# Trunk layer with spatial gating, causal convolution and gated projections, 2048 tokens

A Trainium2 kernel in Tile, and a series of changes to it. Each change is traced through the code, then its result is given.

The kernel processes 2048 tokens as two super-blocks of 1024, each split again into two blocks of 512. Most float32 products are made from F32R high and low parts, and many of the large ones use a seven-product block scheme whose operands fill the 28 slots of ring `B`; weights pass through rings `r`, `s` and `w`, results through PSUM rings `ps` and `pq`, and intermediates through DRAM tiles. A list `seq` issues the steps with weights loaded ahead, while `more` feeds the convolution steps in between. Semaphores come from tracked reads and writes of tiles, and `plan.fix_order` chains the instructions of each engine in the order that `schedule` found. `schedule` takes an operation only when its inputs are done and its ring has a slot to give.

## The inputs

The reference program's inputs, by name, type and shape:

~~~text
x: float32 [1, 2048, 1024]
p: float32 [1, 1, 2048, 256]
norm_g: float32 [1, 1024]
w_in: float32 [1, 1024, 8192]
b_in: float32 [1, 8192]
a_ln_g: float32 [1, 1024]
a_ln_b: float32 [1, 1024]
a_ws: float32 [1, 8, 128, 128]
a_bs: float32 [1, 8, 128]
b_conv_w: float32 [1, 31, 1024]
b_conv_b: float32 [1, 1024]
b_gn_g: float32 [1, 1024]
b_gn_b: float32 [1, 1024]
w_pa: float32 [1, 1024, 1024]
w_pb: float32 [1, 1024, 1024]
w_out: float32 [1, 1024, 1024]
ple_norm_g: float32 [1, 1024]
w_ple_gate: float32 [1, 1024, 1024]
w_ple: float32 [1, 256, 1024]
final_g: float32 [1024]
~~~

## The kernel

This version passes the check below.

~~~python
from contextlib import ExitStack
import concourse.bass as bass
import concourse.tile as tile
from concourse import mybir
from concourse._compat import with_exitstack
F32 = mybir.dt.float32
F32R = mybir.dt.float32r
AF = mybir.ActivationFunctionType
ALU = mybir.AluOpType
PSUM = bass.MemoryType.PSUM
P = 128
S = 2048
D = 1024
KT = D // P
TAPS = 31
HALO = TAPS - 1
PLE_K = 2
T = 512
NB = S // T
NT = T // P
RMS_EPS = 1e-6
LN_EPS = 1e-5
LATENCY, SAME = 130.0, {"dve": 60.0, "act": 60.0}
TABLE, DMA_NS, DMA_RATE = 1283.0, 2000.0, 360.0
WINDOW, GRACE, SWITCH = 1500, 50.0, 100
W = 2 * T
NS = S // W
WARM = 12
AHEAD, PACE = 12.0, (0.35, 0.35, 0.2, 0.65, 0.5)
LAG = (600, 600, 600, 600, 1000)
EARLY = 24
BUFS = {"B": 28, "c": 2, "d": 4, "w": 7, "r": 4, "s": 4, "a": 7, "n": 4}
ORDER = "G0 A0 z0 A1 G1 a0 b0 A2 z1 G2 a1 b1 A3 z2 G3 a2 b2 z3 a3 b3".split()
ORDER = [(o[0], int(o[1])) for o in ORDER]
PARTS = ("T1", "B11", "B22", "B21", "T2", "T3", "T4")
ALL = slice(0, T)
class Plan:
    def __init__(self, tc):
        self.tc = tc
        self.ops = []
        self.seen = {}
        self.rings = {}
        self.far = set()
        self.lag = 0
        self.rank = []
    def add(self, engine, ns, ins, out, *ins_, also=(), table=None):
        me, wait, tiles = len(self.ops), set(), set()
        aps = [(a, False) for a in ins_ if hasattr(a, "offset")] + [(a, True) for a in (out, *also)]
        for a, writes in aps:
            if a.space not in (bass.MemoryType.SB, PSUM) and a.name not in self.far:
                continue
            row = a.ap[0][0]
            first = a.offset % row
            last = first + sum(step * (n - 1) for step, n in a.ap[1:])
            past = self.seen.get(a.name)
            if past is None:
                past = self.seen[a.name] = []
                t = a.tensor
                self.rings.setdefault(t.tag, (t.tag_meta.bufs, []))[1].append(a.name)
            tiles.add(a.name)
            whole = a.space == PSUM
            over = [op for f, l, op, w in past if (w or writes) and (whole or (f <= last and first <= l))]
            wait.update(over)
            if writes:
                past[:] = [p for p in past if not (first <= p[0] and p[1] <= last)]
            past.append((first, last, me, writes))
        wait.discard(me)
        self.ops.append((engine, ns, ins, wait, tiles, table))
        self.rank.append(me + self.lag)
    def fix_order(self):
        ops, seq = self.ops, self.schedule()
        last = {}
        for i in seq:
            engine, many = ops[i][0], ops[i][2]
            for ins in many if isinstance(many, list) else [many]:
                if engine in last:
                    info = mybir.DependencyInfo(mybir.DependencyClass.NoSync, mybir.DependencyReason.DATA)
                    self.tc.add_manual_dep(ins.ins, last[engine], info, reason="plan")
                last[engine] = ins.ins.name
    def schedule(self):
        ops, rank = self.ops, self.rank
        n = len(ops)
        by_rank = sorted(range(n), key=lambda i: rank[i])
        users = [[] for _ in range(n)]
        left = [len(op[3]) for op in ops]
        for i, op in enumerate(ops):
            for p in op[3]:
                users[p].append(i)
        ring_of = {t: tag for tag, (_, ts) in self.rings.items() for t in ts}
        place = {t: k for _, ts in self.rings.values() for k, t in enumerate(ts)}
        uses = {}
        for op in ops:
            for t in op[4]:
                uses[t] = uses.get(t, 0) + 1
        opened = {tag: 0 for tag in self.rings}
        freed = {tag: [] for tag in self.rings}
        begun, last_use = set(), {}
        done = [0.0] * n
        cand = {e: set() for e in ("pe", "dve", "act", "dma")}
        ready = [0.0] * n
        for i in range(n):
            if not left[i]:
                cand[ops[i][0]].add(i)
        free = dict.fromkeys(cand, 0.0)
        table, order, oldest, gone = None, [], 0, [False] * n
        def slot(i):
            at = 0.0
            for t in ops[i][4]:
                if t in begun:
                    continue
                tag = ring_of[t]
                bufs = self.rings[tag][0]
                k = place[t]
                if opened[tag] != k:
                    return None
                if k >= bufs:
                    if len(freed[tag]) <= k - bufs:
                        return None
                    at = max(at, sorted(freed[tag])[k - bufs])
            return at
        while len(order) < n:
            while gone[by_rank[oldest]]:
                oldest += 1
            best = None
            for e, c in cand.items():
                picks = []
                for i in c:
                    if rank[i] > rank[by_rank[oldest]] + WINDOW:
                        continue
                    at = slot(i)
                    if at is not None:
                        picks.append((max(free[e], ready[i], at), i))
                if not picks:
                    continue
                t0 = min(picks)[0]
                near = [(t, i) for t, i in picks if t <= t0 + GRACE]
                start, i = min(near, key=lambda p: rank[p[1]] + (0 if ops[p[1]][5] in (None, table) else SWITCH))
                if best is None or start < best[0]:
                    best = (start, e, i)
            start, e, i = best
            ns = ops[i][1]
            if ops[i][5] not in (None, table) or isinstance(ops[i][2], list) and len(ops[i][2]) > 1:
                table = ops[i][5]
                ns += TABLE
            free[e] = start + ns
            done[i] = start + ns + (DMA_NS if e == "dma" else 0.0)
            cand[e].remove(i)
            gone[i] = True
            order.append(i)
            for t in ops[i][4]:
                if t not in begun:
                    begun.add(t)
                    opened[ring_of[t]] += 1
                uses[t] -= 1
                last_use[t] = max(last_use.get(t, 0.0), done[i] + LATENCY)
                if not uses[t]:
                    freed[ring_of[t]].append(last_use[t])
            for u in users[i]:
                same = ops[u][0] == e
                ready[u] = max(ready[u], done[i] + (SAME.get(e, 0.0) if same else LATENCY))
                left[u] -= 1
                if not left[u]:
                    cand[ops[u][0]].add(u)
        return order
class Sup:
    def __init__(self, s):
        self.s = s
        self.tok = slice(s * W, (s + 1) * W)
        self.at, self.raw, self.bv = {}, None, {}
        self.gu, self.sz, self.sg, self.hc = {}, {}, {}, {}
class Block:
    def __init__(self, i):
        self.i, self.s, self.h = i, i // 2, slice(i % 2 * T, i % 2 * T + T)
        self.tok = slice(i * T, (i + 1) * T)
        self.r = None
@with_exitstack
def hybrid_trunk_kernel(
    ctx, tc, x, xT, pT, w_s, w_v, w_pa, w_pb, w_pb2, w_out, w_pg, w_ple, wsT, bs, vecs, b_in, b_v, conv_w, consts, outT
):
    nc = tc.nc
    pe = nc.tensor
    cst = ctx.enter_context(tc.tile_pool(name="cst", bufs=1))
    sb = ctx.enter_context(tc.tile_pool(name="sb", bufs=1))
    psp = ctx.enter_context(tc.tile_pool(name="psp", bufs=1, space=PSUM))
    far = ctx.enter_context(tc.tile_pool(name="far", bufs=1, space=bass.MemoryType.DRAM))
    plan = Plan(tc)
    def tt(out, a, b, op):
        plan.add("dve", out.free_size() / 0.96 + 152, nc.vector.tensor_tensor(out, a, b, op), out, a, b)
    def stt(out, a, s, b, op0, op1):
        ins = nc.vector.scalar_tensor_tensor(out, a, s, b, op0, op1)
        plan.add("dve", out.free_size() / 0.96 + (152 if isinstance(s, float) else 211), ins, out, a, s, b)
    def ts(out, a, s0, s1, op0, op1=ALU.bypass):
        ins = nc.vector.tensor_scalar(out, a, s0, s1, op0, op1)
        plan.add("dve", out.free_size() / (0.96 if a.space == PSUM or out.free_size() < 256 else 1.92) + 170, ins, out, a, s0, s1)
    def ac(out, a, func, **kw):
        both = func == AF.Ln
        load = [nc.scalar.preload_act_table_set("natural_log_exp_and_others")] if both else []
        ins = nc.scalar.copy(out, a) if func == AF.Copy and not kw else nc.scalar.activation(out, a, func, **kw)
        table = None if func in (AF.Copy, AF.Identity, AF.Square) else AF.Ln if func == AF.Exp else func
        ns = out.free_size() / 1.2 + (163 if a.space == PSUM else 195) + 97 * sum(not isinstance(v, float) for v in kw.values())
        extra = [kw["accum_out"]] if "accum_out" in kw else []
        plan.add("act", ns, load + [ins], out, a, kw.get("bias"), kw.get("scale"), also=extra, table=table)
    def mm(out, lhsT, rhs, start, stop, **kw):
        n = rhs.free_size() / 2.4
        ns = 4 * n + 9 if rhs.dtype == F32 else n + 13.5
        plan.add("pe", ns, pe.matmul(out, lhsT=lhsT, rhs=rhs, start=start, stop=stop, **kw), out, lhsT, rhs)
    def words(a):
        return a.bitcast(F32) if a.dtype == F32R else a
    def dma(out, a):
        ns = 4 * P * out.free_size() / DMA_RATE
        plan.add("dma", ns, nc.sync.dma_start(words(out), words(a)), out, a)
    def memset(out, value):
        plan.add("dve", out.free_size() / 1.92 + 129, nc.vector.memset(out, value), out)
    def ring(tag, shape, dt=F32):
        return sb.tile([P, *shape], dt, name=tag, tag=tag, bufs=BUFS[tag])
    def work(dt=F32):
        return ring("a", [T], dt)
    class Tiles(list):
        pass
    def slots(n, dt=F32R):
        four = [[ring("B", [2, T], dt) for _ in range(n)] for _ in range(KT // 2)]
        out = []
        for i in range(n):
            out.append(Tiles(four[k // 2][i][:, k % 2, :] for k in range(KT)))
            out[i].tiles = [f[i] for f in four]
        return out
    def psum(tag="ps", bufs=6):
        return psp.tile([P, T], F32, name=tag, tag=tag, bufs=bufs)
    def dram(name, shape):
        t = far.tile([P, *shape], F32, name=name, tag=name)
        plan.far.add(t.name if hasattr(t, "name") else t[:].name)
        return t
    zero = work(F32R)
    memset(words(zero), 0.0)
    for _ in range(WARM):
        ps = psum()
        mm(ps, zero[:, :P], zero, True, True)
    eps = cst.tile([P, 2], F32, name="eps")
    memset(eps[:, 0:1], RMS_EPS)
    memset(eps[:, 1:2], LN_EPS)
    vec = cst.tile([P, 8, KT], F32, name="vec")
    g_x, g_aln, b_aln, b_cv, g_gn, b_gn, g_pl, g_fi = (vec[:, i, :] for i in range(8))
    half = cst.tile([P, 3, KT], F32, name="half")
    con = cst.tile([P, 2, P], F32, name="con")
    ident, o1024 = con[:, 0, :], con[:, 1, :]
    conr = cst.tile([P, 2, P], F32R, name="conr")
    centre, o128 = conr[:, 0, :], conr[:, 1, :]
    bi = cst.tile([P, 64], F32, name="bi")
    ws = cst.tile([P, KT, P], F32, name="ws")
    bt = cst.tile([P, KT, P], F32, name="bt")
    cw = cst.tile([P, KT, TAPS], F32, name="cw")
    shapes = {"xs": [3, 2 * NT], "bst": [2 * NT, 2, 6], "mv": [2 * NT, 2], "vs": [3, 2 * NT]}
    small = {k: cst.tile([P, *v], F32, name=k) for k, v in shapes.items()}
    def load_vectors():
        dma(vec, vecs)
    def load_constants():
        for i, g in enumerate((g_pl, g_fi)):
            ts(half[:, i, :], g, -0.5, None, ALU.mult)
        ts(half[:, 2, :], b_aln, float(D), None, ALU.mult)
        dma(con, consts[:, 0:2, :])
    def load_more_constants():
        con2 = work()[:, : 2 * P].rearrange("p (c i) -> p c i", i=P)
        dma(con2, consts[:, 2:4, :])
        ac(conr, con2, AF.Copy)
        dma(bi, b_in)
        dma(cw, conv_w)
        none = work()[:, : KT * HALO].rearrange("p (g i) -> p g i", i=HALO)
        memset(none, 0.0)
        dma(glu[:, :, :HALO], none)
    def setup_mixer():
        dma(ws, wsT)
        dma(bt, bs.partition_broadcast(P))
        memset(ws[64:128, :, 0:64], 0.0)
        for c in range(2):
            ps = psum()
            mm(ps, o1024, ws[:, 4 * c : 4 * c + 4, :], True, True)
            pv = ps.rearrange("p (g i) -> p g i", i=P)
            for j in range(4):
                g = 4 * c + j
                stt(bt[:, g, :], pv[:, j, :], half[:, 2, g : g + 1], bt[:, g, :], ALU.mult, ALU.add)
    kept_w = {}
    ple = dram("ple", [KT, S])
    part_a = dram("part_a", [KT, S])
    glu = dram("glu", [KT, HALO + S])
    far_of = [{k: dram(f"{k}{s}", [KT, W]) for k in ("V", "ya", "yb", "ga", "gb", "zb")} for s in range(NS)]
    far_of[1]["ybsum"] = dram("ybsum", [KT // 2, 4, T])
    far_of[1]["m"] = dram("m", [KT, W])
    def split(hi, lo, src):
        ac(hi, src, AF.Copy)
        tt(lo, src, words(hi), ALU.subtract)
    def load_w(w, n, keep=False, stay=False, use=True):
        shape = list(w.shape[1:])[1:]
        if stay:
            hi, lo = (ring("B", [2, T], F32R).rearrange("p c (k i) -> p (c k) i", i=P) for _ in range(2))
        else:
            hi, lo = ring("w", shape, F32R), ring("w", shape, F32R)
        kept = kept_w.get((w.name, n))
        if kept and use:
            for t, d in zip((hi, lo), kept):
                dma(t, d)
            return hi, lo
        raw = ring("r", shape)
        dma(raw, w[n])
        split(hi, lo, raw)
        if keep:
            kept = kept_w[w.name, n] = [dram(f"{w.name}_{n}{p}", shape) for p in "hl"]
            for t, d in zip((hi, lo), kept):
                dma(d, t)
        return hi, lo
    def load_units(s, w, pairs, keep=True):
        got = [[] for _ in pairs]
        if (w.name, pairs[0], 0) in kept_w:
            for i in range(7):
                for n, g in zip(pairs, got):
                    g.append(ring("w", [2, KT // 2, P], F32R))
                    dma(g[i], kept_w[w.name, n, i])
            return got
        src = []
        for n in pairs:
            raw = [ring("r", [2, T]) for _ in range(2)]
            for i in range(2):
                dma(raw[i], w[n, i].rearrange("p (c i) -> p c i", i=T))
            a21, a11, a22, a12 = raw[0][:, 0, :], raw[0][:, 1, :], raw[1][:, 0, :], raw[1][:, 1, :]
            src.append({"a21": a21, "a11": a11, "a22": a22, "a12": a12})
        def total(out, a, b):
            for q in src:
                q[out] = ring("s", [T])
                tt(q[out], q[a], q[b], ALU.add)
        total("s1", "a21", "a22")
        total("s2", "a11", "s1")
        for i, name in enumerate(("s1", "a11", "s4", "a12", "s2", "s3", "a22")):
            if name == "s4":
                total("s4", "a12", "s2")
            if name == "s3":
                total("s3", "a11", "a21")
            for n, q, g in zip(pairs, src, got):
                t = ring("w", [2, KT // 2, P], F32R)
                flat = t.rearrange("p c k i -> p c (k i)")
                split(flat[:, 0, :], flat[:, 1, :], q[name])
                g.append(t)
                if keep:
                    d = kept_w[w.name, n, i] = dram(f"{w.name}{n}_{i}", [2, KT // 2, P])
                    dma(d, t)
        return got
    def product(w, xh, xl, h=ALL):
        hi, lo = w
        ps = psum()[:, h]
        most = list(range(KT - 2))
        order = [(a, k) for k in most for a in "hm"] + [("l", k) for k in most] + [(a, k) for k in (KT - 2, KT - 1) for a in "hml"]
        for j, (a, k) in enumerate(order):
            mm(ps, (lo if a == "l" else hi)[:, k, :], (xl if a == "m" else xh)[k][:, h], j == 0, j == 3 * KT - 1)
        return ps
    def part(ps, w, x, start):
        n = KT // 2
        order = [(a, k) for k in range(n) for a in "hm"] + [("l", k) for k in range(n)]
        for j, (a, k) in enumerate(order):
            wk, xk = w[:, int(a == "l"), k, :], x[int(a == "m")][k]
            mm(ps, wk, xk, start and j == 0, j == 3 * n - 1, skip_group_check=True)
    def parts_of_unit(w, X):
        s1, a11, s4, a12, s2, s3, a22 = w
        e = psum()
        part(e, s1, X["T1"], True)
        p5 = work()
        ac(p5, e, AF.Copy, scale=-1.0)
        yield
        a = psum()
        part(a, a11, X["B11"], True)
        b = psum()
        ac(b, a, AF.Copy, scale=-1.0)
        yield
        part(e, s4, X["B22"], False)
        yield
        part(a, a12, X["B21"], False)
        yield
        part(b, s2, X["T2"], False)
        u2 = work()
        ac(u2, b, AF.Copy)
        tt(u2, e, u2, ALU.subtract)
        yield
        part(b, s3, X["T3"], False)
        tt(p5, b, p5, ALU.add)
        yield
        part(b, a22, X["T4"], False)
        return {(0, 0): a, (0, 1): u2, (1, 0): b, (1, 1): p5}
    def units(ws, X):
        todo, out = [parts_of_unit(w, X) for w in ws], {}
        while len(out) < len(ws):
            for i, u in enumerate(todo):
                try:
                    next(u)
                except StopIteration as end:
                    out[i] = end.value
        return [out[i] for i in range(len(ws))]
    def unit(w, X):
        return units([w], X)[0]
    def activated(got, func, n0):
        out = {}
        for (q, h), src in got.items():
            dst = src if src.space != PSUM else work()
            ac(dst, src, func, bias=bi[:, n0 + q : n0 + q + 1])
            out[q, h] = dst
        return out
    def rsqrt(v, e, out, h=ALL, t=None, y=None):
        if t is None:
            t, y = work()[:, h], work()[:, h]
        ac(t, v, AF.Ln, bias=eps[:, e : e + 1])
        ac(y, t, AF.Exp, scale=-0.5)
        ac(t, y, AF.Square)
        stt(t, v, (RMS_EPS, LN_EPS)[e], t, ALU.add, ALU.mult)
        stt(out, t, 3.0, y, ALU.subtract, ALU.mult)
    def rsqrt_small(v, e, out, tmp):
        ac(tmp, v, AF.Ln, bias=eps[:, e : e + 1])
        ac(out, tmp, AF.Exp, scale=-0.5)
        tt(tmp, out, out, ALU.mult)
        stt(tmp, v, (RMS_EPS, LN_EPS)[e], tmp, ALU.add, ALU.mult)
        stt(out, tmp, 3.0, out, ALU.subtract, ALU.mult)
        ts(out, out, -0.5, None, ALU.mult)
    def add_square(acc, src, first, sq):
        if first:
            ac(acc, src, AF.Square)
            return
        ac(sq, src, AF.Square)
        tt(acc, acc, sq, ALU.add)
    def p_split(i):
        b = blocks[i]
        b.ph, b.pl = (ring("d", [PLE_K, T], F32R) for _ in range(2))
        for k in range(PLE_K):
            p = work()
            dma(p, pT[:, k, b.tok])
            split(b.ph[:, k, :], b.pl[:, k, :], p)
    def st_ple(i, c, w):
        hi, lo = w
        b = blocks[i]
        for j in range(4):
            ps = psum()
            for k in range(PLE_K):
                wh, wl = hi[:, 2 * j + k, :], lo[:, 2 * j + k, :]
                mm(ps, wh, b.ph[:, k, :], k == 0, False)
                mm(ps, wh, b.pl[:, k, :], False, False)
                mm(ps, wl, b.ph[:, k, :], False, k == PLE_K - 1)
            t = work()
            ac(t, ps, AF.Copy)
            dma(ple[:, 4 * c + j, b.tok], t)
    def x_square(b, t):
        b.xs = small["xs"]
        xt = ring("r", [D])
        dma(xt, x[b.s * W + t * P : b.s * W + (t + 1) * P, :])
        ac(xt, xt, AF.Square, accum_out=b.xs[:, 0, t : t + 1])
    def x_rms(b, h):
        c = slice(h * NT, h * NT + NT)
        v, r, tmp = (b.xs[:, i, c] for i in range(3))
        ts(v, v, 1.0 / D, None, ALU.mult)
        rsqrt_small(v, 0, r, tmp)
    def x_spread(b, h):
        if h == 1:
            b.rx = ring("r", [2, T])
        ps, dg = psum(), work()
        for t in range(NT):
            r = b.xs[:, 1, h * NT + t : h * NT + t + 1]
            ts(dg[:, t * P : (t + 1) * P], ident, r, float(D), ALU.mult, ALU.mult)
        mm(ps, o1024, dg, True, True)
        ac(b.rx[:, h, :], ps, AF.Copy)
    def put(b, name, k, src):
        hi, lo = b.at[name]
        split(hi[k], lo[k], src)
    def x_raw(b, k):
        if k == 0:
            b.raw = slots(2)
        hi, lo = b.raw
        for kt in (k, 4 + k):
            xt = work()
            dma(xt, xT[:, kt, b.tok.start + T : b.tok.stop])
            ac(hi[kt], xt, AF.Copy, scale=g_x[:, kt : kt + 1])
            stt(lo[kt], xt, g_x[:, kt : kt + 1], words(hi[kt]), ALU.mult, ALU.subtract)
    def x_quarters(b, k):
        names = ("B11", "B21", "T1", "T2", "T3", "T4", "B22")
        for n in names:
            if k % 2 == 0:
                two = [ring("B", [2, T], F32R) for _ in range(2)]
                for hl, t in zip(b.at.setdefault(n, ([], [])), two):
                    hl.extend(t[:, i, :] for i in range(2))
        x1, x2 = (ring("r", [2, T]) for _ in range(2))
        for xt, kt in ((x1, k), (x2, 4 + k)):
            dma(xt, xT[:, kt, b.tok].rearrange("p (c i) -> p c i", i=T))
            stt(xt, xt, g_x[:, kt : kt + 1], b.rx, ALU.mult, ALU.mult)
        b11, b12, b21, b22 = x1[:, 0, :], x1[:, 1, :], x2[:, 0, :], x2[:, 1, :]
        put(b, "B11", k, b11)
        put(b, "B21", k, b21)
        tt(b11, b11, b12, ALU.subtract)
        put(b, "T1", k, b11)
        tt(b11, b22, b11, ALU.add)
        put(b, "T2", k, b11)
        tt(b12, b12, b22, ALU.subtract)
        put(b, "T3", k, b12)
        tt(b21, b21, b11, ALU.subtract)
        put(b, "T4", k, b21)
        put(b, "B22", k, b22)
    def st_v(b, h, j, w):
        c, kk = divmod(j, 4)
        hi, lo = w
        if kk == 0:
            b.vps, b.bst = [psum() for _ in range(NT)], small["bst"]
            if h == 1:
                b.bv[c] = ring("s", [T])
                dma(b.bv[c], b_v[c * T : (c + 1) * T].partition_broadcast(P))
        for k in range(2):
            kt = kk + 4 * k
            two = [x[kt] for x in b.raw] if h == 1 else [x[kk] for x in b.at[f"B{k + 1}1"]]
            for t in range(NT):
                hs, ls = (a[:, t * P : (t + 1) * P] for a in two)
                mm(b.vps[t], hs, hi[:, k, :], kt == 0, False)
                mm(b.vps[t], ls, hi[:, k, :], False, False)
                mm(b.vps[t], hs, lo[:, k, :], False, kt == KT - 1)
        if kk == 3:
            for t in range(NT):
                v = work()
                if h == 1:
                    r = b.xs[:, 1, h * NT + t : h * NT + t + 1]
                    stt(v, b.vps[t], r, b.bv[c], ALU.mult, ALU.add)
                else:
                    tt(v, b.vps[t], b.bv[c], ALU.add)
                ac(v, v, AF.Gelu_apprx_tanh)
                st = b.bst[:, h * NT + t, c, :]
                plan.add("dve", 682, nc.vector.bn_stats(st, v), st, v)
                dma(far_of[b.s]["V"][:, h * NT + t, c * T : (c + 1) * T], v)
    def v_rms(b):
        b.mv = mv = small["mv"]
        b.vs = s = small["vs"]
        for t in range(2 * NT):
            plan.add("dve", 80, nc.vector.bn_aggr(mv[:, t, :], b.bst[:, t]), mv[:, t, :], b.bst[:, t])
        ts(s[:, 0, :], mv[:, :, 1], 1.0, None, ALU.mult)
        rsqrt_small(s[:, 0, :], 1, s[:, 1, :], s[:, 2, :])
        stt(s[:, 2, :], mv[:, :, 0], -1.0, s[:, 1, :], ALU.mult, ALU.mult)
    def v_group(b, g):
        v = ring("r", [2 * NT, P])
        dma(v, far_of[b.s]["V"][:, :, g * P : (g + 1) * P])
        for t in range(2 * NT):
            ac(v[:, t, :], v[:, t, :], AF.Identity, scale=b.vs[:, 1, t : t + 1], bias=b.vs[:, 2, t : t + 1])
        return v
    def put_y(y, b, name, g, h):
        dma(far_of[b.s][name][:, g, h * T : (h + 1) * T], y)
    def st_u(b, j, w):
        b.gu[j] = activated(unit(w, b.at), AF.Gelu_apprx_tanh, 2 * j)
    def st_za(b, j, w):
        vs = [v_group(b, 2 * j + q) for q in range(2)]
        sz = activated(unit(w, b.at), AF.Silu, 16 + 2 * j)
        gu = b.gu.pop(j)
        for (q, h), z in sz.items():
            g = 2 * j + q
            pm = psum()
            for t in range(NT):
                mm(pm[:, t * P : (t + 1) * P], vs[q][:, h * NT + t, :], ws[:, g, :], t == 0, True, skip_group_check=True)
            u = gu[q, h]
            tt(z, z, u, ALU.mult)
            y3, p3 = (a.rearrange("p (t i) -> p t i", i=P) for a in (u, pm))
            stt(y3, p3, g_aln[:, g : g + 1], bt[:, g : g + 1, :].broadcast_to([P, NT, P]), ALU.mult, ALU.add)
            tt(u, u, z, ALU.mult)
            put_y(u, b, "ya", g, h)
    def st_keep(b, j, w, func, n0, name):
        keep_unit(b, j, unit(w, b.at), func, n0, name)
    def keep_unit(b, j, got, func, n0, name):
        for (q, h), t in activated(got, func, n0 + 2 * j).items():
            dma(far_of[b.s][name][:, 2 * j + q, h * T : (h + 1) * T], t)
        done.add((name, b.s, j))
    def st_gate(b, j, w):
        b.sg[j] = activated(unit(w, b.at), AF.Sigmoid, 32 + 2 * j)
    def st_ab(b, j, w):
        got, sg = unit(w, b.at), b.sg.pop(j)
        for (q, h), src in got.items():
            g = 2 * j + q
            t = sg[q, h]
            stt(t, src, bi[:, 24 + g : 25 + g], t, ALU.add, ALU.mult)
            at = HALO + b.s * W + h * T
            dma(glu[:, g, at : at + T], t)
        for q in range(2):
            conv(b, 2 * j + q)
    behind = []
    done = {None}
    def more(n=10**6):
        for i in range(n):
            if not behind or behind[0][1] not in done:
                return i
            behind.pop(0)[0]()
        return n
    def conv(b, g):
        a, hcs = [], []
        def load():
            hc = ring("c", [HALO + W])
            hcs.append(hc)
            dma(hc, glu[:, g, b.s * W : b.s * W + W + HALO])
        def tap(j):
            def go():
                plan.lag = LAG[pace.now]
                if j == 0:
                    a.extend(ring("d", [W]) for _ in range(2))
                src, dst, s = hcs[0][:, j : j + W], a[j % 2], cw[:, g, j : j + 1]
                if j == 0:
                    ac(dst, src, AF.Identity, bias=b_cv[:, g : g + 1], scale=s)
                elif j == 1:
                    ac(dst, src, AF.Copy, scale=s)
                else:
                    stt(dst, src, s, dst, ALU.mult, ALU.add)
                plan.lag = 0
            return go
        def mean():
            tt(a[0], a[0], a[1], ALU.add)
        def centred(h):
            c, sq = (t[:, h * T : (h + 1) * T] for t in a)
            hi, lo = ring("n", [T], F32R), ring("n", [T], F32R)
            split(hi, lo, c)
            xc = centred.xc = psum("pq", 2)
            mm(xc, centre, hi, True, False)
            mm(xc, centre, lo, False, True)
            ac(sq, xc, AF.Square)
            hi, lo = ring("n", [T], F32R), ring("n", [T], F32R)
            split(hi, lo, sq)
            var = centred.var = psum("pq", 2)
            mm(var, o128, hi, True, False)
            mm(var, o128, lo, False, True)
        def sums():
            plan.lag = LAG[pace.now]
            y_sums(b, "yb", g - KT // 2)
            plan.lag = 0
        def finish_b(h):
            y, t = (t[:, h * T : (h + 1) * T] for t in a)
            rsqrt(centred.var, 1, y, t=t, y=y)
            stt(y, centred.xc, -0.5, y, ALU.mult, ALU.mult)
            ac(y, y, AF.Silu, bias=b_gn[:, g : g + 1], scale=g_gn[:, g : g + 1])
            z = ring("n", [T])
            dma(z, far_of[b.s]["zb"][:, g, h * T : (h + 1) * T])
            tt(z, y, z, ALU.mult)
            put_y(z, b, "yb", g, h)
        behind.insert(max(0, len(behind) - EARLY), (load, None))
        behind.extend([(f, None) for f in [tap(j) for j in range(TAPS)] + [mean]])
        for h in range(2):
            behind.extend([(lambda h=h: centred(h), None), (lambda h=h: finish_b(h), ("zb", b.s, g // 2))])
        if b.s and g >= KT // 2:
            behind.append((sums, None))
    def y_sums(b, name, k):
        x1, x2 = (ring("d", [2, T]) for _ in range(2))
        for t, kt in ((x1, k), (x2, 4 + k)):
            dma(t, far_of[b.s][name][:, kt, :].rearrange("p (c i) -> p c i", i=T))
        b11, b12, b21, b22 = x1[:, 0, :], x1[:, 1, :], x2[:, 0, :], x2[:, 1, :]
        tt(b11, b11, b12, ALU.subtract)
        tt(b12, b12, b22, ALU.subtract)
        tt(b22, b22, b11, ALU.add)
        tt(b21, b21, b22, ALU.subtract)
        for i, t in enumerate((x1, x2)):
            dma(far_of[b.s][name + "sum"][:, k, 2 * i : 2 * i + 2, :], t)
    def split_load(hi, lo, src):
        t = ring("d", [2, T])
        dma(t, src)
        split(hi, lo, t)
    def y_part(b, name, part):
        b.y = {} if not hasattr(b, "y") else b.y
        sums = {"T1": 0, "T3": 1, "T4": 2, "T2": 3}
        for k in (0, 2):
            if part in sums:
                src = far_of[b.s][name + "sum"][:, k : k + 2, sums[part], :]
            else:
                kt, h = 4 * (part[1] == "2") + k, T * (part[2] == "2")
                src = far_of[b.s][name][:, kt : kt + 2, h : h + T]
            two = [ring("B", [2, T], F32R) for _ in range(2)]
            split_load(*two, src)
            for hl, t in zip(b.y.setdefault((name, part), ([], [])), two):
                hl.extend(t[:, i, :] for i in range(2))
    def y_parts(b, name):
        for p in PARTS:
            y_part(b, name, p)
    def found(b, name):
        return {p: b.y[name, p] for p in PARTS}
    def gate_tile(b, name, n):
        t = work()
        dma(t, far_of[b.s][name][:, n, b.h])
        return t
    def y_load(b, name):
        b.y = {} if not hasattr(b, "y") else b.y
        b.y[name] = hi, lo = slots(2)
        for k in range(KT):
            t = work()
            dma(t, far_of[b.s][name][:, k, b.h])
            split(hi[k], lo[k], t)
    def st_pa(b, n, w):
        t = gate_tile(b, "ga", n)
        tt(t, product(w, *b.y["ya"]), t, ALU.mult)
        dma(part_a[:, n, b.tok], t)
    def m_load(b):
        b.mh, b.ml = slots(2)
        for k in (0, 2, 4):
            split_load(b.mh.tiles[k // 2], b.ml.tiles[k // 2], far_of[b.s]["m"][:, k : k + 2, b.h])
    def st_pb(b, n, w):
        if n == 0:
            b.mh, b.ml = slots(2)
        t, m = gate_tile(b, "gb", n), work()
        dma(m, part_a[:, n, b.tok])
        tt(t, product(w, *b.y["yb"]), t, ALU.mult)
        tt(t, m, t, ALU.add)
        split(b.mh[n], b.ml[n], t)
    def st_pb2(b, js, ws):
        for j, got in zip(js, units(ws, found(b, "yb"))):
            for q, h in ((0, 1), (1, 1), (0, 0), (1, 0)):
                src, n, i = got[q, h], 2 * j + q, blocks[2 * b.s + h]
                t, m = gate_tile(i, "gb", n), work()
                dma(m, part_a[:, n, i.tok])
                tt(t, src, t, ALU.mult)
                tt(t, m, t, ALU.add)
                if n < 6:
                    dma(far_of[b.s]["m"][:, n, i.h], t)
                else:
                    split(i.mh[n], i.ml[n], t)
    def st_out(b, n, w, h=ALL, first=None):
        first = n == 0 if first is None else first
        xt = work()[:, h]
        dma(xt, xT[:, n, b.i * T + h.start : b.i * T + h.stop])
        if first and h.start == 0:
            (b.X,) = slots(1, F32)
            b.xnh, b.xnl = slots(2)
            b.ss, b.r = ring("s", [T]), None
        x1 = b.X[n][:, h]
        tt(x1, product(w, b.mh, b.ml, h), xt, ALU.add)
        add_square(b.ss[:, h], x1, first, xt)
    def rms(b, h=ALL):
        if b.r is None:
            b.r = ring("s", [T])
        ps = psum()[:, h]
        mm(ps, o1024, b.ss[:, h], True, True)
        rsqrt(ps, 0, b.r[:, h], h)
    def x1_norm(b, k, h=ALL):
        t = work()[:, h]
        stt(t, b.X[k][:, h], half[:, 0, k : k + 1], b.r[:, h], ALU.mult, ALU.mult)
        split(b.xnh[k][:, h], b.xnl[k][:, h], t)
    def st_pgate(b, n, w, h=ALL, p=None):
        first = n == 0
        if p is None:
            p = work()
            dma(p, ple[:, n, b.tok])
        s = work()[:, h]
        ac(s, product(w, b.xnh, b.xnl, h), AF.Sigmoid)
        x2 = b.X[n][:, h]
        tt(s, s, p, ALU.mult)
        tt(x2, x2, s, ALU.add)
        add_square(b.ss[:, h], x2, first, s)
    def finish(b, k, h=ALL):
        o = b.X[k][:, h]
        stt(o, o, half[:, 1, k : k + 1], b.r[:, h], ALU.mult, ALU.mult)
        if k % 2:
            dma(outT[:, k - 1 : k + 1, b.i * T + h.start : b.i * T + h.stop], b.X.tiles[k // 2][:, :, h])
    blocks = [Block(i) for i in range(NB)]
    sups = [Sup(s) for s in range(NS)]
    seq = []
    def do(f, *a):
        seq.append((0.0, None, lambda w: f(*a)))
    def std(w, n, f, *a):
        b = a[0]
        late = w in (w_out, w_pg)
        keep, use = late and b.i == 0, not (late and b.s)
        seq.append((5.5, lambda: load_w(w, n, keep, use=use), lambda got: f(*a, got)))
    def two(b, n0, j, f, *more):
        seq.append((19.1, lambda: load_units(b.s, w_s, [n0 // 2 + j])[0], lambda got: f(b, j, got, *more)))
    def pair(load, run):
        seq.append((19.1, load, run))
        seq.append((19.1, None, lambda w: None))
    def mix(products, rest):
        n = len(products) - 2
        for j, p in enumerate(products):
            std(*p)
            for r in rest[max(0, j - 1) * len(rest) // n : j * len(rest) // n]:
                do(*r)
    def v_items(b, h):
        return [(w_v, j, st_v, b, h, j) for j in range(8)]
    def ple_of(i, c, w):
        if w:
            ple_w[c] = w
        st_ple(i, c, ple_w[c])
    ple_w = {}
    def front(b, first, then):
        def G(j):
            two(b, 32, j, st_gate)
            two(b, 24, j, st_ab)
        def A(j):
            two(b, 0, j, st_u)
            two(b, 16, j, st_za)
        def zb(j):
            two(b, 40, j, st_keep, AF.Silu, 40, "zb")
        def ga(j):
            two(b, 48, j, st_keep, AF.Sigmoid, 48, "ga")
        def gb(j):
            two(b, 56, j, st_keep, AF.Sigmoid, 56, "gb")
        square = [(x_square, b, t) for t in range(2 * NT)]
        rms, spread = ([(f, b, h) for h in range(2)] for f in (x_rms, x_spread))
        quarters = [(x_quarters, b, k) for k in range(4)]
        if first:
            beside = [square[4:6], square[6:], rms[1:], [], square[:2] + spread[1:], square[2:4], rms[:1] + [(p_split, 0)], [(p_split, 1)]]
            for j, v in enumerate(v_items(b, 1)):
                if j < 4:
                    do(x_raw, b, j)
                if j == 1:
                    do(load_constants)
                std(*v)
                for e in beside[j]:
                    do(*e)
            do(load_more_constants)
            for j in range(2 * NB):
                i, c = divmod(j, 2)
                seq.append((5.5, (lambda c=c: load_w(w_ple, c)) if i == 0 else None, lambda got, i=i, c=c: ple_of(i, c, got)))
                if j == 0:
                    do(*spread[0])
                if c:
                    do(*quarters[i])
                    if i + 2 < NB:
                        do(p_split, i + 2)
            for j in range(8):
                seq.append((5.5, lambda j=j: load_w(w_v, j, True), lambda got, j=j: st_v(b, 0, j, got)))
            do(setup_mixer)
        else:
            for j, v in enumerate(v_items(b, 1)):
                std(*v)
                if j == 0:
                    do(*spread[0])
                if j >= 4:
                    do(*quarters[j - 4])
            mix(v_items(b, 0), [])
        do(v_rms, b)
        if not first:
            do(pace, 3)
        for f, j in ORDER:
            if (f, j) == ORDER[-1]:
                do(*then)
            dict(G=G, A=A, z=zb, a=ga, b=gb)[f](j)
    def part_a_of(s, rest):
        both = blocks[2 * s : 2 * s + 2]
        for j in range(KT):
            us = 11.0
            seq.append((us, lambda j=j: load_w(w_pa, j), lambda got, j=j: [st_pa(i, j, got) for i in both]))
            for r in rest[j * len(rest) // KT : (j + 1) * len(rest) // KT]:
                do(*r)
    def back(s, then):
        b, i1, i0 = sups[s], *blocks[2 * s : 2 * s + 2]
        if s == 0:
            i0, i1 = i1, i0
            for n in range(KT):
                std(w_pb, n, st_pb, i0, n)
                if n == 4:
                    do(y_load, i1, "yb")
            for n in range(KT):
                std(w_pb, n, st_pb, i1, n)
        else:
            pair(lambda: load_units(s, w_pb2, [0, 1], False), lambda ws: st_pb2(b, [0, 1], ws))
            for j in (2, 3):
                if j == 3:
                    do(m_load, i0)
                    do(m_load, i1)
                seq.append((19.1, lambda j=j: load_units(s, w_pb2, [j], False), lambda ws, j=j: st_pb2(b, [j], ws)))
        for n in range(KT):
            std(w_out, n, st_out, i0, n)
        mix([(w_out, n, st_out, i1, n) for n in range(KT)], [(rms, i0)] + [(x1_norm, i0, k) for k in range(KT)])
        mix([(w_pg, n, st_pgate, i0, n) for n in range(KT)], [(rms, i1)] + [(x1_norm, i1, k) for k in range(KT)])
        rest = [(rms, i0)] + [(finish, i0, k) for k in range(KT)]
        if then:
            mix([(w_pg, n, st_pgate, i1, n) for n in range(KT)], rest[:5] + then[:1] + rest[5:] + then[1:])
            return [(rms, i1)] + [(finish, i1, k) for k in range(KT)]
        held = {}
        def last(n, h):
            def run(w):
                held[n] = w or held[n]
                if n % 2 == 0 and w:
                    held["p"] = ring("d", [2, T])
                    dma(held["p"], ple[:, n : n + 2, i1.tok])
                p = held.setdefault((n, "p"), held["p"][:, n % 2, :])
                st_pgate(i1, n, held[n], h, p[:, h])
            return run
        halves = [slice(0, T // 2), slice(T // 2, T)]
        for n in range(KT):
            seq.append((2.9, lambda n=n: load_w(w_pg, n, stay=n < 6, use=False), last(n, halves[0])))
            if n == 2:
                do(rms, i0)
        rest = [(finish, i0, k) for k in range(KT)]
        rest[4:4] = [(rms, i1, halves[0])]
        for n in range(KT):
            seq.append((2.9, None, last(n, halves[1])))
            for r in rest[n * len(rest) // KT : (n + 1) * len(rest) // KT]:
                do(*r)
        do(rms, i1, halves[1])
        for h in halves:
            for k in range(KT):
                do(finish, i1, k, h)
    def y_both(s, name):
        for i in blocks[2 * s : 2 * s + 2]:
            y_load(i, name)
    def pace(i):
        pace.now = i
    pace(0)
    do(load_vectors)
    front(sups[0], True, (y_both, 0, "ya"))
    b = sups[1]
    early = [(x_square, b, t) for t in (4, 5, 6, 7)] + [(x_rms, b, 1)] + [(x_raw, b, k) for k in range(4)]
    do(pace, 1)
    part_a_of(0, early + [(x_square, b, t) for t in range(4)] + [(x_rms, b, 0), (x_spread, b, 1)])
    do(pace, 2)
    front(sups[1], False, (y_load, blocks[0], "yb"))
    do(pace, 4)
    part_a_of(1, back(0, [(y_load, i, "ya") for i in blocks[2:]]))
    seq.append((0.0, None, lambda w: more()))
    do(y_parts, sups[1], "yb")
    back(1, [])
    got, ahead, at = {}, 0, 0.0
    due = 0.0
    for j, (us, load, run) in enumerate(seq):
        while ahead < len(seq) and (ahead <= j or at < (AHEAD if j > 12 else 6.0)):
            n, ld, _ = seq[ahead]
            if callable(ld):
                got[ahead] = ld()
            elif ld == "same":
                got[ahead] = next(got[k] for k in range(ahead - 1, -1, -1) if k in got)
            at += n
            ahead += 1
        run(got.get(j))
        at -= us
        due += us * PACE[pace.now]
        due -= more(int(due))
        if not behind:
            due = 0.0
    plan.fix_order()
def kernel(**inputs):
    import numpy as np
    import concourse.bacc as bacc
    from concourse.bass_utils import run_bass_kernel_spmd
    def arr(name):
        return np.asarray(inputs[name])
    def wtiles(w):
        k, n = w.shape
        return w.reshape(k // P, P, n // P, P).transpose(2, 1, 0, 3)
    def cols(v):
        return v.reshape(-1, P).T
    x = arr("x")[0]
    p = arr("p")[0, 0]
    w_in = arr("w_in")[0]
    names = ["norm_g", "a_ln_g", "a_ln_b", "b_conv_b", "b_gn_g", "b_gn_b", "ple_norm_g"]
    eye = np.eye(P, dtype=np.float32)
    one = np.ones((P, P), np.float32)
    def pairs(w):
        n = w.shape[1] // P // 2
        w = w.reshape(2, 4, P, n, 2, P).transpose(3, 0, 2, 4, 1, 5)[:, :, :, ::-1]
        return w.reshape(n, 2, P, D)
    arrays = {
        "x": x,
        "xT": x.reshape(S, KT, P).transpose(2, 1, 0),
        "pT": p.reshape(S, PLE_K, P).transpose(2, 1, 0),
        "w_s": pairs(w_in),
        "w_v": w_in[:, D : 2 * D].reshape(2, 4, P, 2, 512).transpose(3, 1, 2, 0, 4).reshape(8, P, 2, 512),
        "w_pa": wtiles(arr("w_pa")[0]),
        "w_pb": wtiles(arr("w_pb")[0]),
        "w_pb2": pairs(arr("w_pb")[0]),
        "w_out": wtiles(arr("w_out")[0]),
        "w_pg": wtiles(arr("w_ple_gate")[0]),
        "w_ple": arr("w_ple")[0].reshape(2, P, 2, 4, P).transpose(2, 1, 3, 0, 4).reshape(2, P, 8, P),
        "wsT": arr("a_ws")[0].transpose(2, 0, 1),
        "bs": arr("a_bs")[0],
        "vecs": np.stack([cols(arr(n)[0]) for n in names] + [cols(arr("final_g"))], axis=1),
        "b_in": cols(arr("b_in")[0]),
        "b_v": arr("b_in")[0, D : 2 * D],
        "conv_w": arr("b_conv_w")[0].reshape(TAPS, KT, P).transpose(2, 1, 0),
        "consts": np.stack([eye, one / D, eye - one / P, one / P], axis=1),
    }
    arrays = {k: np.ascontiguousarray(v) for k, v in arrays.items()}
    nc = bacc.Bacc("TRN2", target_bir_lowering=False, num_devices=1, dynamic_dma_scratch_size=1024)
    args = [
        nc.dram_tensor(k, v.shape, mybir.dt.from_np(v.dtype), kind="ExternalInput").ap() for k, v in arrays.items()
    ]
    args.append(nc.dram_tensor("outT", (P, KT, S), F32, kind="ExternalOutput").ap())
    with tile.TileContext(nc) as tc:
        hybrid_trunk_kernel(tc, *args)
    r = run_bass_kernel_spmd(nc, [arrays], core_ids=[0])
    return r.results[0]["outT"].transpose(2, 1, 0).reshape(1, S, D)
~~~

## The check

Each version is built for the chip and then run in the instruction-level simulator with its race detector on. The run must end, and the outputs must be finite and agree with the reference within bounds. A version can fail by a data race (a PSUM bank conflict among them), a semaphore race, a deadlock, NaN or inf, wrong values, a read of memory that it has not written, or a refusal by the build. The simulator fills memory that was never written with NaN and refuses most reads of bytes that still belong to an earlier tile. Tile gives a tile its slot at its first write; tiles of one tag take their slots in the order in which the code first writes them, while other ready work may be reordered; a deadlock over slots is found when the kernel is built.

## Change 1, to the kernel above

~~~diff
--- before.py
+++ after.py
@@ -175,7 +175,7 @@
         self.r = None
 @with_exitstack
 def hybrid_trunk_kernel(
-    ctx, tc, x, xT, pT, w_s, w_v, w_pa, w_pb, w_pb2, w_out, w_pg, w_ple, wsT, bs, vecs, b_in, b_v, conv_w, consts, outT
+    ctx, tc, x, xT, pT, w_s, w_v, w_pa, w_pa2, w_pb, w_pb2, w_out, w_pg, w_ple, wsT, bs, vecs, b_in, b_v, conv_w, consts, outT
 ):
     nc = tc.nc
     pe = nc.tensor
@@ -283,7 +283,8 @@
     part_a = dram("part_a", [KT, S])
     glu = dram("glu", [KT, HALO + S])
     far_of = [{k: dram(f"{k}{s}", [KT, W]) for k in ("V", "ya", "yb", "ga", "gb", "zb")} for s in range(NS)]
-    far_of[1]["ybsum"] = dram("ybsum", [KT // 2, 4, T])
+    for k in ("ya", "yb"):
+        far_of[1][k + "sum"] = dram(k + "sum", [KT // 2, 4, T])
     far_of[1]["m"] = dram("m", [KT, W])
     def split(hi, lo, src):
         ac(hi, src, AF.Copy)
@@ -454,7 +455,7 @@
     def x_spread(b, h):
         if h == 1:
             b.rx = ring("r", [2, T])
-        ps, dg = psum(), work()
+        ps, dg = psum("pq", 2), work()
         for t in range(NT):
             r = b.xs[:, 1, h * NT + t : h * NT + t + 1]
             ts(dg[:, t * P : (t + 1) * P], ident, r, float(D), ALU.mult, ALU.mult)
@@ -684,6 +685,13 @@
         t = gate_tile(b, "ga", n)
         tt(t, product(w, *b.y["ya"]), t, ALU.mult)
         dma(part_a[:, n, b.tok], t)
+    def st_pa2(b, js, ws):
+        for j, got in zip(js, units(ws, found(b, "ya"))):
+            for (q, h), src in got.items():
+                n, i = 2 * j + q, blocks[2 * b.s + h]
+                t = gate_tile(i, "ga", n)
+                tt(t, src, t, ALU.mult)
+                dma(part_a[:, n, i.tok], t)
     def m_load(b):
         b.mh, b.ml = slots(2)
         for k in (0, 2, 4):
@@ -719,10 +727,10 @@
         x1 = b.X[n][:, h]
         tt(x1, product(w, b.mh, b.ml, h), xt, ALU.add)
         add_square(b.ss[:, h], x1, first, xt)
-    def rms(b, h=ALL):
+    def rms(b, h=ALL, bank=("ps", 6)):
         if b.r is None:
             b.r = ring("s", [T])
-        ps = psum()[:, h]
+        ps = psum(*bank)[:, h]
         mm(ps, o1024, b.ss[:, h], True, True)
         rsqrt(ps, 0, b.r[:, h], h)
     def x1_norm(b, k, h=ALL):
@@ -790,7 +798,7 @@
         rms, spread = ([(f, b, h) for h in range(2)] for f in (x_rms, x_spread))
         quarters = [(x_quarters, b, k) for k in range(4)]
         if first:
-            beside = [square[4:6], square[6:], rms[1:], [], square[:2] + spread[1:], square[2:4], rms[:1] + [(p_split, 0)], [(p_split, 1)]]
+            beside = [[], square[4:6], square[6:] + rms[1:], [], square[:2] + spread[1:], square[2:4], rms[:1] + [(p_split, 0)], [(p_split, 1)]]
             for j, v in enumerate(v_items(b, 1)):
                 if j < 4:
                     do(x_raw, b, j)
@@ -803,7 +811,7 @@
             for j in range(2 * NB):
                 i, c = divmod(j, 2)
                 seq.append((5.5, (lambda c=c: load_w(w_ple, c)) if i == 0 else None, lambda got, i=i, c=c: ple_of(i, c, got)))
-                if j == 0:
+                if j == 1:
                     do(*spread[0])
                 if c:
                     do(*quarters[i])
@@ -827,6 +835,9 @@
             if (f, j) == ORDER[-1]:
                 do(*then)
             dict(G=G, A=A, z=zb, a=ga, b=gb)[f](j)
+            if not first and (f, j) in (("z", 1), ("z", 2)):
+                do(y_sums, b, "ya", 2 * j - 2)
+                do(y_sums, b, "ya", 2 * j - 1)
     def part_a_of(s, rest):
         both = blocks[2 * s : 2 * s + 2]
         for j in range(KT):
@@ -834,6 +845,14 @@
             seq.append((us, lambda j=j: load_w(w_pa, j), lambda got, j=j: [st_pa(i, j, got) for i in both]))
             for r in rest[j * len(rest) // KT : (j + 1) * len(rest) // KT]:
                 do(*r)
+    def part_a_of2(b, rest0, rest1):
+        for js, rest in (([0, 1], rest0), ([2, 3], rest1)):
+            for r in rest:
+                do(*r)
+            if js[0] == 0:
+                pair(lambda js=js: load_units(b.s, w_pa2, js, False), lambda ws, js=js: st_pa2(b, js, ws))
+            else:
+                pair(lambda js=js: load_units(b.s, w_pa2, js, False), lambda ws, js=js: st_pa2(b, js, ws))
     def back(s, then):
         b, i1, i0 = sups[s], *blocks[2 * s : 2 * s + 2]
         if s == 0:
@@ -857,8 +876,8 @@
         mix([(w_pg, n, st_pgate, i0, n) for n in range(KT)], [(rms, i1)] + [(x1_norm, i1, k) for k in range(KT)])
         rest = [(rms, i0)] + [(finish, i0, k) for k in range(KT)]
         if then:
-            mix([(w_pg, n, st_pgate, i1, n) for n in range(KT)], rest[:5] + then[:1] + rest[5:] + then[1:])
-            return [(rms, i1)] + [(finish, i1, k) for k in range(KT)]
+            mix([(w_pg, n, st_pgate, i1, n) for n in range(KT)], then[:3] + rest + then[3:4])
+            return [(rms, i1, ALL, ("pq", 2))] + [(finish, i1, k) for k in range(KT)] + then[4:]
         held = {}
         def last(n, h):
             def run(w):
@@ -899,14 +918,13 @@
     do(pace, 2)
     front(sups[1], False, (y_load, blocks[0], "yb"))
     do(pace, 4)
-    part_a_of(1, back(0, [(y_load, i, "ya") for i in blocks[2:]]))
-    seq.append((0.0, None, lambda w: more()))
-    do(y_parts, sups[1], "yb")
+    rest = back(0, [(y_part, sups[1], "ya", p) for p in PARTS])
+    part_a_of2(sups[1], rest, [(lambda: more(),), (y_parts, sups[1], "yb")])
     back(1, [])
     got, ahead, at = {}, 0, 0.0
     due = 0.0
     for j, (us, load, run) in enumerate(seq):
-        while ahead < len(seq) and (ahead <= j or at < (AHEAD if j > 12 else 6.0)):
+        while ahead < len(seq) and (ahead <= j or at < (AHEAD if j > 12 else 5.0)):
             n, ld, _ = seq[ahead]
             if callable(ld):
                 got[ahead] = ld()
@@ -949,6 +967,7 @@
         "w_s": pairs(w_in),
         "w_v": w_in[:, D : 2 * D].reshape(2, 4, P, 2, 512).transpose(3, 1, 2, 0, 4).reshape(8, P, 2, 512),
         "w_pa": wtiles(arr("w_pa")[0]),
+        "w_pa2": pairs(arr("w_pa")[0]),
         "w_pb": wtiles(arr("w_pb")[0]),
         "w_pb2": pairs(arr("w_pb")[0]),
         "w_out": wtiles(arr("w_out")[0]),
~~~

The second super-block's `w_pa` products now go through `load_units`, `y_parts`-style operands and a new `st_pa2`, and some PSUM rings and early steps are rearranged. Two things are to be checked: whether each `y_sums` call on `ya` follows the `st_za` writes of both groups it reads, and whether the `B` slots that `yb` parts need can be freed by the `st_pa2` products issued after them.

`ORDER` contains `A2 z1` and `A3 z2`, and the new calls follow `z1` and `z2`. After `z1` they pass k = 0 and 1, and `y_sums` reads groups `k` and `4 + k`: 0, 4, 1 and 5. `st_za` writes groups `2 * j + q`, so these come from `A0` and `A2`. After `z2`, k is 2 and 3, and groups 2, 6, 3 and 7 come from `A1` and `A3`. Every group is stored in both halves before the call, and `ya` is a tracked DRAM tile, so each load waits for those stores.

The seven `ya` parts take 4 `B` tiles each, all 28. `part_a_of2` issues `y_parts` on `yb`, 28 more, ahead of the products of pairs 2 and 3, the last readers of `ya`. Those products use `w`, `ps` and `a`; the waiting loads hold only `d` tiles. `schedule` passes over an operation whose `slot` is `None`. The 42 operations of `y_parts` and 202 of `st_pa2` lie inside `WINDOW`, 1500, so the products run and release the 28 slots.

Verdict: it passes the check.

Result: the version passed the check.

## Change 2, on top of change 1

~~~diff
--- before.py
+++ after.py
@@ -480,7 +480,10 @@
                 two = [ring("B", [2, T], F32R) for _ in range(2)]
                 for hl, t in zip(b.at.setdefault(n, ([], [])), two):
                     hl.extend(t[:, i, :] for i in range(2))
-        x1, x2 = (ring("r", [2, T]) for _ in range(2))
+        if b.s == 0 and k % 2:
+            x1, x2 = (ring("c", [HALO + W])[:, :W].rearrange("p (c i) -> p c i", i=T) for _ in range(2))
+        else:
+            x1, x2 = (ring("r", [2, T]) for _ in range(2))
         for xt, kt in ((x1, k), (x2, 4 + k)):
             dma(xt, xT[:, kt, b.tok].rearrange("p (c i) -> p c i", i=T))
             stt(xt, xt, g_x[:, kt : kt + 1], b.rx, ALU.mult, ALU.mult)
@@ -638,7 +641,7 @@
         if b.s and g >= KT // 2:
             behind.append((sums, None))
     def y_sums(b, name, k):
-        x1, x2 = (ring("d", [2, T]) for _ in range(2))
+        x1, x2 = (ring("r" if name == "ya" else "d", [2, T]) for _ in range(2))
         for t, kt in ((x1, k), (x2, 4 + k)):
             dma(t, far_of[b.s][name][:, kt, :].rearrange("p (c i) -> p c i", i=T))
         b11, b12, b21, b22 = x1[:, 0, :], x1[:, 1, :], x2[:, 0, :], x2[:, 1, :]
~~~

The odd `x_quarters` steps of the first super-block take their two buffers from ring `c` instead of `r`, and `y_sums` on `ya` takes its two from `r` instead of `d`. Two things are to be checked: whether the two `c` slots are released before the first `conv` load takes them, and whether the `r` slots free up in first-write order among `y_sums`, `v_group` and the weight loads.

Ring `c` has 2 slots of 1054 words, and `[:, :W]` uses 1024 of them. Steps k = 1 and k = 3 each open two tiles, whose 1024 used words are written by `dma` and last read within the same step. An odd step opens no `B` tile, since that happens only under `if k % 2 == 0`. The even step 2 needs 8 slots back from `b.raw`, whose last reader, `st_v` at step 7 of half 1, is issued earlier. The first `conv` load is queued by `st_ab` in unit `G0`, after all four steps, so its slot is released by earlier code alone.

Ring `r` has 4 slots. In the second super-block `load_units` on `w_s` finds its key in `kept_w` and fills only `w`, so no unit's weights compete for `r`. The order is two `v_group` tiles of `A2`, four tiles of `y_sums` for k = 0 and 1, two of `A3`, then four more. The `v_group` tiles end with their `pm` products, the `y_sums` tiles with their stores. Each wait points at work issued before it.

Verdict: it passes the check.

Result: the version passed the check.

## Change 3, on top of change 2

~~~diff
--- before.py
+++ after.py
@@ -801,7 +801,7 @@
         rms, spread = ([(f, b, h) for h in range(2)] for f in (x_rms, x_spread))
         quarters = [(x_quarters, b, k) for k in range(4)]
         if first:
-            beside = [[], square[4:6], square[6:] + rms[1:], [], square[:2] + spread[1:], square[2:4], rms[:1] + [(p_split, 0)], [(p_split, 1)]]
+            beside = [square[4:6], square[6:], rms[1:], [], square[:2] + spread[1:], square[2:4], rms[:1] + [(p_split, 0)], [(p_split, 1)]]
             for j, v in enumerate(v_items(b, 1)):
                 if j < 4:
                     do(x_raw, b, j)
@@ -814,7 +814,7 @@
             for j in range(2 * NB):
                 i, c = divmod(j, 2)
                 seq.append((5.5, (lambda c=c: load_w(w_ple, c)) if i == 0 else None, lambda got, i=i, c=c: ple_of(i, c, got)))
-                if j == 1:
+                if j == 2:
                     do(*spread[0])
                 if c:
                     do(*quarters[i])
~~~

In the first super-block, the early `x_square` steps move one product forward, and `x_spread` for half 0 is queued at `j == 2` instead of `j == 1`. Two things are to be checked: whether all `x_square` columns of `xs` that `x_rms` reads are written before it, and whether `b.rx[:, 0, :]` is written before the first `x_quarters` reads it.

`x_rms` for half 1 reads columns 4 to 7 of `xs`. `square[4:6]` and `square[6:]` now stand in `beside[0]` and `beside[1]`, and `rms[1:]` in `beside[2]`, ahead of step 3, where `st_v` uses the scales. Columns 0 to 3 come from `beside[4]` and `beside[5]`, ahead of `rms[:1]` in `beside[6]`. The columns are all written first.

`b.rx` is one `r` tile of 2 × 512 words. `x_spread(b, 1)`, queued in `beside[4]`, opens it and writes `b.rx[:, 1, :]` only. In the loop over `2 * NB`, c is 1 at `j == 1`, so `do(*quarters[0])` is queued there; `do(*spread[0])` is queued at `j == 2`, one step later. `x_quarters` with k = 0 executes `stt(xt, xt, g_x[:, kt : kt + 1], b.rx, ALU.mult, ALU.mult)`, which reads both halves. Dependencies follow code order, so the later write of half 0 waits for this read.

Ring `r` has 4 slots, and weight buffers and `x_square` buffers passed through it earlier. Half 0 of the `b.rx` slot therefore still holds an earlier tile's bytes when it is read, and on a chip the scales would be stale too.

Verdict: it reads memory that it has not written, or goes out of bounds.

Result: the version read memory that it had not written, or went out of bounds.

~~~text
RuntimeError: Attempt to read data for sbuf tensor r_396 (id: 72) accessed memory that's potentially conflicting with
  - r_390 (line 215, id: 70)
~~~

## Change 4, on top of change 1

~~~diff
--- before.py
+++ after.py
@@ -455,7 +455,7 @@
     def x_spread(b, h):
         if h == 1:
             b.rx = ring("r", [2, T])
-        ps, dg = psum("pq", 2), work()
+        ps, dg = psum(), work()
         for t in range(NT):
             r = b.xs[:, 1, h * NT + t : h * NT + t + 1]
             ts(dg[:, t * P : (t + 1) * P], ident, r, float(D), ALU.mult, ALU.mult)
@@ -798,7 +798,7 @@
         rms, spread = ([(f, b, h) for h in range(2)] for f in (x_rms, x_spread))
         quarters = [(x_quarters, b, k) for k in range(4)]
         if first:
-            beside = [[], square[4:6], square[6:] + rms[1:], [], square[:2] + spread[1:], square[2:4], rms[:1] + [(p_split, 0)], [(p_split, 1)]]
+            beside = [square[4:6], square[6:], rms[1:], [], square[:2] + spread[1:], square[2:4], rms[:1] + [(p_split, 0)], [(p_split, 1)]]
             for j, v in enumerate(v_items(b, 1)):
                 if j < 4:
                     do(x_raw, b, j)
@@ -811,7 +811,7 @@
             for j in range(2 * NB):
                 i, c = divmod(j, 2)
                 seq.append((5.5, (lambda c=c: load_w(w_ple, c)) if i == 0 else None, lambda got, i=i, c=c: ple_of(i, c, got)))
-                if j == 1:
+                if j == 0:
                     do(*spread[0])
                 if c:
                     do(*quarters[i])
@@ -924,7 +924,7 @@
     got, ahead, at = {}, 0, 0.0
     due = 0.0
     for j, (us, load, run) in enumerate(seq):
-        while ahead < len(seq) and (ahead <= j or at < (AHEAD if j > 12 else 5.0)):
+        while ahead < len(seq) and (ahead <= j or at < (AHEAD if j > 12 else 6.0)):
             n, ld, _ = seq[ahead]
             if callable(ld):
                 got[ahead] = ld()
~~~

`x_spread` returns to the `ps` ring, the early `x_square` steps and the first super-block's half-0 `x_spread` are queued earlier, and the initial look-ahead limit becomes 6.0. Two things are to be checked: whether the `ps` ring can give `x_spread` a bank while `b.vps` holds four, and whether the `r` slots shared by the weight loads and `x_square` are released in the order their next writers need.

Ring `ps` has 6 tiles of 512 F32 words, one 2 KiB bank each as the Trainium skill's PSUM page gives it. `x_spread(b, 1)` follows step 4, which opened four banks for `b.vps`; the previous four were read out at step 3. Four and one fit in six. `x_spread(b, 0)` comes at `j == 0` after the second `b.vps` was read at step 7, and ahead of `quarters[0]` at `j == 1`. In the second super-block half 0 follows step 0, again four and one, while `conv` uses `pq`.

Ring `r` has 4 slots. An `x_square` buffer ends with its one `ac`. A weight buffer ends with `split`, which needs two of 7 `w` slots: load n of `w_v` waits for tiles of loads n - 4 and n - 3. At 5.5 per step, limit 6.0 leaves at most one earlier product pending when load n is issued, and `AHEAD`, 12.0, at most two. Product n - 3 is therefore already issued, and the slots return by earlier code. `b.rx` holds one `r` slot until `quarters[3]`, leaving three for the rest.

Verdict: it passes the check.

Result: the version passed the check.

## Change 5, on top of change 2

~~~diff
--- before.py
+++ after.py
@@ -814,7 +814,7 @@
             for j in range(2 * NB):
                 i, c = divmod(j, 2)
                 seq.append((5.5, (lambda c=c: load_w(w_ple, c)) if i == 0 else None, lambda got, i=i, c=c: ple_of(i, c, got)))
-                if j == 1:
+                if j == 0:
                     do(*spread[0])
                 if c:
                     do(*quarters[i])
@@ -838,9 +838,6 @@
             if (f, j) == ORDER[-1]:
                 do(*then)
             dict(G=G, A=A, z=zb, a=ga, b=gb)[f](j)
-            if not first and (f, j) in (("z", 1), ("z", 2)):
-                do(y_sums, b, "ya", 2 * j - 2)
-                do(y_sums, b, "ya", 2 * j - 1)
     def part_a_of(s, rest):
         both = blocks[2 * s : 2 * s + 2]
         for j in range(KT):
~~~

`x_spread` for half 0 of the first super-block is queued at `j == 0`, and the `y_sums` calls on `ya` after units `z1` and `z2` are removed. Two things are to be checked: whether `xs` holds the half-0 scales when `x_spread` reads them, and whether every part of `yasum` that `y_part` reads for `ya` has been written.

`x_rms(b, 0)` stands in `beside[6]`, after `square[:2]` in `beside[4]` and `square[2:4]` in `beside[5]`, which fill columns 0 to 3 of `xs`. The loop over `2 * NB` comes after that whole list, so `x_spread(b, 0)` at `j == 0` finds its four scales, and it writes `b.rx[:, 0, :]` ahead of `quarters[0]` at `j == 1`. This place holds.

`back(0, [(y_part, sups[1], "ya", p) for p in PARTS])` begins with `T1`. For `T1`, `T2`, `T3` and `T4`, `y_part` loads from `far_of[b.s][name + "sum"]`, here the DRAM tile `yasum` of 4 × 4 × 512 words a partition. The only line that stores there is the last `dma` of `y_sums`, with `name` equal to `"ya"`. After the diff the one caller of `y_sums` left is `sums` inside `conv`, and it passes `"yb"`.

Of those words none is ever written, so in the simulator they hold NaN. The `T1` step, mixed in among the `w_pg` products, twice copies two unwritten rows of 512 words into a `d` tile, and `split` turns them into operands of `st_pa2`. On a chip the products would take whatever that memory held.

Verdict: it produces NaN or inf.

Result: the version produced NaN or inf.

~~~text
NonfiniteError: yasum_122 has 131072 nan elements, 100%
~~~

## Change 6, on top of change 4

~~~diff
--- before.py
+++ after.py
@@ -27,7 +27,7 @@
 NS = S // W
 WARM = 12
 AHEAD, PACE = 12.0, (0.35, 0.35, 0.2, 0.65, 0.5)
-LAG = (600, 600, 600, 600, 1000)
+LAG = 600
 EARLY = 24
 BUFS = {"B": 28, "c": 2, "d": 4, "w": 7, "r": 4, "s": 4, "a": 7, "n": 4}
 ORDER = "G0 A0 z0 A1 G1 a0 b0 A2 z1 G2 a1 b1 A3 z2 G3 a2 b2 z3 a3 b3".split()
@@ -591,7 +591,7 @@
             dma(hc, glu[:, g, b.s * W : b.s * W + W + HALO])
         def tap(j):
             def go():
-                plan.lag = LAG[pace.now]
+                plan.lag = LAG
                 if j == 0:
                     a.extend(ring("d", [W]) for _ in range(2))
                 src, dst, s = hcs[0][:, j : j + W], a[j % 2], cw[:, g, j : j + 1]
@@ -619,7 +619,7 @@
             mm(var, o128, hi, True, False)
             mm(var, o128, lo, False, True)
         def sums():
-            plan.lag = LAG[pace.now]
+            plan.lag = LAG
             y_sums(b, "yb", g - KT // 2)
             plan.lag = 0
         def finish_b(h):
@@ -638,7 +638,7 @@
         if b.s and g >= KT // 2:
             behind.append((sums, None))
     def y_sums(b, name, k):
-        x1, x2 = (ring("d", [2, T]) for _ in range(2))
+        x1, x2 = (ring("r" if name == "ya" else "d", [2, T]) for _ in range(2))
         for t, kt in ((x1, k), (x2, 4 + k)):
             dma(t, far_of[b.s][name][:, kt, :].rearrange("p (c i) -> p c i", i=T))
         b11, b12, b21, b22 = x1[:, 0, :], x1[:, 1, :], x2[:, 0, :], x2[:, 1, :]
@@ -649,9 +649,8 @@
         for i, t in enumerate((x1, x2)):
             dma(far_of[b.s][name + "sum"][:, k, 2 * i : 2 * i + 2, :], t)
     def split_load(hi, lo, src):
-        t = ring("d", [2, T])
-        dma(t, src)
-        split(hi, lo, t)
+        dma(lo, src)
+        split(hi, lo, words(lo))
     def y_part(b, name, part):
         b.y = {} if not hasattr(b, "y") else b.y
         sums = {"T1": 0, "T3": 1, "T4": 2, "T2": 3}
@@ -677,10 +676,8 @@
     def y_load(b, name):
         b.y = {} if not hasattr(b, "y") else b.y
         b.y[name] = hi, lo = slots(2)
-        for k in range(KT):
-            t = work()
-            dma(t, far_of[b.s][name][:, k, b.h])
-            split(hi[k], lo[k], t)
+        for k in range(0, KT, 2):
+            split_load(hi.tiles[k // 2], lo.tiles[k // 2], far_of[b.s][name][:, k : k + 2, b.h])
     def st_pa(b, n, w):
         t = gate_tile(b, "ga", n)
         tt(t, product(w, *b.y["ya"]), t, ALU.mult)
~~~

`split_load` now loads into `lo` and splits there, `y_load` uses it on tile pairs, `y_sums` on `ya` uses ring `r`, and `LAG` becomes one value. Two things are to be checked: whether `hi` is copied from `lo` before the subtraction overwrites `lo`, and whether loads waiting for `B` slots never hold back work that must free those slots.

`split_load` issues `dma(lo, src)`, then `split` issues `ac(hi, src, AF.Copy)` and `tt(lo, src, words(hi), ALU.subtract)` with `src` equal to `words(lo)`. The `tt` reads `hi`, so it waits for the `ac`, which has by then read `lo`. It rewrites the same 2 × 512 words the transfer filled, all in one F32R output, before any product reads them. In `y_load` the pair k, k + 1 is one tile, and four pairs cover 8 columns.

`y_both` is issued ahead of unit `b3`, wanting 16 `B` tiles while `b.at` holds all 28, and `b3` is their last reader. A waiting transfer now holds no `a` or `d` slot, and `b3` needs only `w`, `ps` and `a`, with `r` and `s` for its weights. `schedule` passes over an operation whose `slot` is `None` and orders it only after the release is recorded, so the `dma` chain never puts it in front. `y_parts` before pairs 2 and 3 and `m_load` before pair 3 wait the same way on products needing no `d`. `y_sums` on `ya` takes `r` slots while `w_s` weights come from `kept_w`, and `LAG` shifts only ranks.

Verdict: it passes the check.

Result: the version passed the check.
